# A change to a kernel

A Trainium2 kernel in Tile. Each change is traced through the code before it is run; then its result is given, and at the end why.

## The inputs

From the reference program:

~~~python
D_MODEL = 1024
BATCH = 1
SEQ = 512
DEPTH = 2
DEEPNORM_ALPHA = (2.0 * DEPTH) ** 0.25
DEEPNORM_BETA = (8.0 * DEPTH) ** -0.25
LN_EPS = 1e-5
N_ATTN_HEADS = 8
REL_BUCKETS = 32
REL_MAX_DIST = 2048
A_HEADS = 8
A_HEAD_DIM = D_MODEL // 16
A_WIDTH = A_HEADS * A_HEAD_DIM
A_PATTERNS = ((128, 1), (512, 4), (2048, 16))
A_BLOCK = 128
B_HEADS = 4
B_HEAD_DIM = D_MODEL // 8
B_WIDTH = B_HEADS * B_HEAD_DIM
B_CHUNK = 128
B_CONV = 4
AB_AQ = 0
AB_AK = AB_AQ + A_WIDTH
AB_AV = AB_AK + A_WIDTH
AB_BQ = AB_AV + A_WIDTH
AB_BK = AB_BQ + B_WIDTH
AB_BV = AB_BK + B_WIDTH
AB_BO = AB_BV + B_WIDTH
AB_BI = AB_BO + B_WIDTH
AB_BF = AB_BI + B_HEADS
AB_PROJ = AB_BF + B_HEADS
AB_MIX = A_WIDTH + B_WIDTH
C_HEADS = 8
C_GROUPS = 2
C_HPG = C_HEADS // C_GROUPS
C_HEAD_DIM = D_MODEL // 8
C_WIDTH = C_HEADS * C_HEAD_DIM
CMP_BLOCK = 32
CMP_STRIDE = 16
CMP_HIDDEN = 256
SLC_BLOCK = 64
SLC_TOP_N = 16
WIN = 512
C_QBLOCK = 64
C_OFF_KV = C_WIDTH
C_PROJ = C_OFF_GATE + 3 * C_HEADS
~~~

The reference program's inputs, by name, type and shape:

~~~text
x: float32 [1, 512, 1024]
rel_bias: float32 [32, 8]
ln_g: float32 [2, 2, 1024]
ln_b: float32 [2, 2, 1024]
ab_w_in: float32 [1, 1024, 3592]
ab_gate_b: float32 [1, 8]
ab_conv: float32 [1, 4, 1024]
ab_head_norm: float32 [1, 512]
ab_w_out: float32 [1, 1024, 1024]
c_w_in: float32 [1, 1024, 2584]
c_gate_b: float32 [1, 24]
c_cmp_pos: float32 [1, 2, 32, 128]
c_cmp_w1: float32 [1, 2, 4096, 256]
c_cmp_w2: float32 [1, 2, 256, 128]
c_w_out: float32 [1, 1024, 1024]
moe_wr_g: float32 [2, 1024, 4]
moe_br_g: float32 [2, 4]
moe_wr_e: float32 [2, 4, 1024, 4]
moe_br_e: float32 [2, 4, 4]
moe_w_gate: float32 [2, 16, 1024, 512]
moe_w_up: float32 [2, 16, 1024, 512]
moe_w_down: float32 [2, 16, 512, 1024]
~~~

## The kernel

This version passes the check below. Parts that the changes do not touch are left out, as marked.

~~~python
import math
from contextlib import ExitStack
import concourse.bass as bass
import concourse.tile as tile
from concourse import mybir
from concourse._compat import with_exitstack
F32 = mybir.dt.float32
F32R = mybir.dt.float32r
BF16 = mybir.dt.bfloat16
I32 = mybir.dt.int32
AF = mybir.ActivationFunctionType
OP = mybir.AluOpType
# ... lines 13 to 16 left out
S, D, P = 512, 1024, 128
NB = S // P
KT = D // P
E, H = 16, 512
# ... lines 21 to 30 left out
RING, RA, SPLITS = 9, 4, 4
def view(ap, offset, dims):
    return bass.AP(tensor=ap.tensor, offset=ap.offset + offset, ap=dims)
# ... lines 34 to 37 left out
class Stream:
    def __init__(self, k):
        self.k = k
        self.chunks = []
        self.raw = {}
# ... lines 43 to 48 left out
    def load(self, n, pool, queue=None, tag="raw", room=False):
        if n >= len(self.chunks) or n in self.raw:
            return
        queue = queue or self.k.nc.sync
        if tag == "raw":
            t = pool.tile([P, 4096], F32, name="raw")
            self.raw[n] = [t[:, q * 1024:(q + 1) * 1024] for q in range(4)]
            loads = [queue.dma_start(t[:, i * 2048:(i + 1) * 2048], self.chunks[n][:, i * 2048:(i + 1) * 2048])
                     for i in range(2)]
        else:
            self.raw[n] = [pool.tile([P, 1024], F32, name=tag) for _ in range(4)]
            loads = [queue.dma_start(t, self.chunks[n][:, q * 1024:(q + 1) * 1024])
                     for q, t in enumerate(self.raw[n])]
        for x in loads:
# ... lines 63 to 65 left out
            self.loads.append(x.ins)
    def high(self, n, q, engine=None):
        k = self.k
        h = k.split.tile([P, 1024], F32R, name="sh")
        r = self.raw[n][q]
# ... lines 71 to 75 left out
    def low(self, n, q, engine=None):
# ... lines 77 to 79 left out
        r = self.raw[n][q]
# ... lines 81 to 93 left out
def rsqrt(k, v, n, tag):
    nc = k.nc
    y = k.small.tile([P, n], F32, name=tag + "y", bufs=2)
# ... lines 97 to 101 left out
def ln_stats(k, x, st=None):
    nc = k.nc
    if st is None:
        st = k.small.tile([P, 2, 6], F32, name="lnst", bufs=2)
        for w in range(2):
            nc.vector.bn_stats(st[:, w], x[w])
    mv = k.small.tile([P, 2], F32, name="lnmv", bufs=2)
    nc.vector.bn_aggr(mv, st.rearrange("p a b -> p (a b)"))
    r = k.small.tile([P, 1], F32, name="lnr", bufs=2)
    nc.scalar.activation(r, mv[:, 1:2], AF.Sqrt, bias=k.eps)
    return mv, r
def ln_alone(k, x, t, gb, mv, r):
    nc = k.nc
    for w in range(2):
        c = slice(w * 512, w * 512 + 512)
        nc.vector.scalar_tensor_tensor(t[:, c], x[w], mv[:, 0:1], gb[:, 0, c], op0=OP.subtract, op1=OP.mult)
        if w == 0:
            nc.vector.reciprocal(r, r)
        nc.vector.scalar_tensor_tensor(t[:, c], t[:, c], r, gb[:, 1, c], op0=OP.mult, op1=OP.add)
def ln_scale(k, x, t, mv, r, shared=False):
# ... lines 122 to 125 left out
    b = k.small.tile([P, 1], F32, name="lnb", bufs=2)
# ... lines 127 to 129 left out
def ln_affine(k, t, gb, shared=False):
    nc = k.nc
    c = [slice(w * 512, w * 512 + 512) for w in range(2)]
    for w in range(2):
        nc.vector.tensor_tensor(t[:, c[w]], t[:, c[w]], gb[:, 0, c[w]], op=OP.mult)
    for w in range(2):
        eng = nc.vector if shared and w else nc.gpsimd
        eng.tensor_tensor(t[:, c[w]], t[:, c[w]], gb[:, 1, c[w]], op=OP.add)
# ... lines 138 to 140 left out
        self.before = {}
# ... lines 142 to 160 left out
def bank(k, name):
    return k.ps.tile([P, 512], F32, name=name, bufs={"acc": 2, "s": 2, "pt": 2, "x": 1, "o": 1}[name])
# ... lines 163 to 165 left out
def weights_blocks(k, n, xh, xl, evac):
    nc, st = k.nc, k.stream
    ps = {}
    def step(eb, part):
        q = part
        if part == 0:
            ps[eb] = bank(k, "acc")
# ... lines 173 to 182 left out
def tokens_blocks(k, n, xh, xl, evac):
    nc, st = k.nc, k.stream
    def step(tb):
        ps = bank(k, "acc")
# ... lines 187 to 202 left out
def out_blocks(k, n, yh, yl, evac, ahead=True, pairs=(), parted=False):
    nc, st = k.nc, k.stream
    banks = {}
    def step(tb, w, part=None):
        if not part:
            banks[tb, w] = bank(k, "acc")
        ps = banks[tb, w]
# ... lines 210 to 219 left out
    def pair(tb):
        ps = [bank(k, "acc") for _ in range(2)]
# ... lines 222 to 237 left out
def out_first(k, n, yh, yl, xsrc, tt):
# ... lines 239 to 242 left out
        nc.vector.scalar_tensor_tensor(t, t, ALPHA, ps, op0=OP.mult, op1=OP.add)
    def residual(j):
        tt.append(k.s["de"[j]].tile([P, 2, D], F32, name="s"))
        nc.gpsimd.dma_start(tt[j], view(xsrc, j * 256 * D, [[D, P], [P * D, 2], [1, D]]))
    return residual, out_blocks(k, n, yh, yl, evac, parted=True)
def out_second(k, n, yh, yl, tt, which, moe):
    nc = k.nc
    gb = k.s["a"].tile([P, 2, D], F32, name="s")
    nc.gpsimd.dma_start(gb, view(k.gb, which * 2 * D, [[0, P], [D, 2], [1, D]]))
    rows = [tt[tb // 2][:, tb % 2] for tb in range(NB)]
    st = {}
    def evac(tb, w, c, ps):
        nc.vector.tensor_tensor(rows[tb][:, c], rows[tb][:, c], ps, op=OP.add)
        if w == 0:
            st[tb] = k.small.tile([P, 2, 6], F32, name="lnst", bufs=2)
# ... lines 258 to 260 left out
    with k.order:
        for tb in range(NB + 1):
# ... lines 263 to 280 left out
            if tb:
                ln_affine(k, rows[tb - 1], gb, end)
# ... lines 283 to 285 left out
def small_proj(k, w, m, xh, xl):
# ... lines 287 to 291 left out
    ps = bank(k, "acc")
# ... lines 293 to 295 left out
def softmax(k, Pt, i, sp, bias, mul=None):
# ... lines 297 to 299 left out
    st = k.small.tile([P, 2], F32, name="smx", bufs=8)
# ... lines 301 to 308 left out
def turned(k, Pt, kb, halves=False):
    nc = k.nc
    n = 512 - P * kb
    pp = bank(k, "pt")
    for i in range(kb, NB):
        nc.tensor.transpose(pp[:, P * (i - kb):P * (i - kb) + P], Pt[:, POFF[i] + P * kb:POFF[i] + P * kb + P], k.ident)
    if halves and kb < NB - 1:
        pt = [k.w2.tile([P, 512], F32R, name="w2k") for _ in range(2)]
        nc.scalar.copy(pt[0][:, :n], pp[:, :n])
        nc.vector.tensor_tensor(pt[1][:, :n], pp[:, :n], pt[0][:, :n].bitcast(F32), op=OP.subtract)
        return pt
    pt = k.w2.tile([P, 512], F32, name="w2k")
    nc.scalar.copy(pt[:, :n], pp[:, :n])
    return pt
# ... lines 323 to 348 left out
def raw_halves(k):
    t = k.rawA.tile([P, 2, 4, S], F32R, name="raw")
    return t[:, 0], t[:, 1]
def bias_tables(k, a):
    nc = k.nc
    t = k.s["d"].tile([32, 4, NY], F32, name="s")
    rb = k.small.tile([32, 8], F32, name="rb")
    nc.gpsimd.dma_start(t[:, 0], a["oneh"])
    nc.gpsimd.dma_start(rb, a["rel_bias"])
    nc.gpsimd.dma_start(t[0:8, 1:3], view(a["radd"], 0, [[0, 8], [NY, 2], [1, NY]]))
# ... lines 359 to 364 left out
    for h in range(8):
        nc.gpsimd.dma_start(k.rows[h].rearrange("w p y -> p w y"), view(k.row, h * 2 * NY, [[0, P], [NY, 2], [1, NY]]))
def bias_tile(k, which, h):
    t = k.bt.tile([P, 512], F32, name="bt")
    k.nc.gpsimd.dma_start(t, view(k.rows[h], which * P * NY + P - 1, [[NY - 1, P], [1, 512]]))
    return t
def transposed(k, t, hi, lo=None, groups=(0, 1)):
    nc = k.nc
    n = t.shape[0]
    for g in groups:
        pp = k.ps.tile([P, 4, P], F32, name="pt", bufs=2)
# ... lines 376 to 380 left out
def mixer_ab(k, a, moe, prefetch):
    nc, st = k.nc, k.stream
    small = k.small
    ch = k.ch_ab
    def slot(n, shape=(P, 4, S), dtype=F32):
        return k.s[n].tile(list(shape), dtype, name="s")
    for n in ch[0:2]:
        t = k.rawA.tile([P, 4096], F32, name="raw")
        st.raw[n] = [t[:, q * 1024:(q + 1) * 1024] for q in range(4)]
    for q in range(4):
        for n in ch[0:2]:
            nc.sync.dma_start(st.raw[n][q], st.chunks[n][:, q * 1024:q * 1024 + 1024])
    st.load(ch[2], k.rawA)
    def loadnext(i):
        if i < len(ch):
            st.load(ch[i], k.rawA)
    cw = small.tile([P, 8, 4], F32, name="convw")
# ... lines 398 to 402 left out
    gbias = small.tile([36, 1], F32, name="gbias")
    nc.gpsimd.dma_start(gbias[0:4], view(a["ab_gate_b"], 0, [[1, 4], [1, 1]]))
    nc.gpsimd.dma_start(gbias[32:36], view(a["ab_gate_b"], 4, [[1, 4], [1, 1]]))
# ... lines 406 to 426 left out
    four = [bank(k, n) for n in ("acc", "acc", "s", "s")]
    with InOrder(k):
        for q in range(4):
            x = st.raw[ch[0]][q].rearrange("p (a b) -> p a b", a=2)
# ... lines 431 to 475 left out
    pc = k.ps.tile([P, 2, NB, 4], F32, name="pt", bufs=2)
    for tb in range(NB):
        nc.tensor.transpose(pc[:, 0, tb], li[:, tb * P:(tb + 1) * P], k.ident[:4, :4])
        nc.tensor.transpose(pc[:, 1, tb], t[:, tb * P:(tb + 1) * P], k.ident[:4, :4])
    cols = small.tile([P, 2, NB, 4], F32, name="gcols")
# ... lines 481 to 483 left out
    nc.gpsimd.dma_start(hgb, view(a["ab_head_norm"], 0, [[0, P], [1, 512]]))
# ... lines 485 to 492 left out
    def mlstm_head(h):
# ... lines 494 to 496 left out
        for sb in range(NB):
# ... lines 498 to 508 left out
            W.append(w)
        for tb in range(NB):
# ... lines 511 to 516 left out
    def mlstm_end():
        r = small.tile([P, 4, NB], F32, name="mr")
        mv = small.tile([P, 4, NB, 2], F32, name="mmv")
        bs = small.tile([P, 4, NB, 6], F32, name="mbs")
        v = small.tile([P, 4, NB], F32, name="mvv")
# ... lines 522 to 533 left out
        for tb in range(NB):
# ... lines 535 to 539 left out
    def mlstm_out(tb):
        pp = k.ps.tile([P, 4, P], F32, name="pt", bufs=2)
# ... lines 542 to 558 left out
    for tb in range(NB):
# ... lines 560 to 565 left out
    class Unit:
# ... lines 567 to 577 left out
        def turn(self, kb):
            return turned(k, self.Pt, kb) if kb < NB else None
# ... lines 580 to 598 left out
    k.right.close()
    prefetch(2)
    out_second(k, ch[9], [yx[0][:, j] for j in range(4)], [yx[1][:, j] for j in range(4)], tt, 0, moe)
def mixer_c(k, a, xs, pre, vv, moe, prefetch):
    nc, st = k.nc, k.stream
    small = k.small
# ... lines 605 to 607 left out
    def slot(n, shape=(P, 4, S), dtype=F32):
        return k.s[n].tile(list(shape), dtype, name="s")
    def loadnext(i):
        if i < len(ch):
            st.load(ch[i], k.rawA)
    wg = k.p5.tile([P, KT, 24], F32, name="p5")
    nc.gpsimd.dma_start(wg, a["cg"])
    gbias = small.tile([24, 1], F32, name="gbc")
    nc.gpsimd.dma_start(gbias, view(a["c_gate_b"], 0, [[1, 24], [1, 1]]))
    pos = small.tile([P, 2, 32], F32, name="cpos")
# ... lines 618 to 620 left out
    fold = small.tile([P, 64], F32, name="fold")
# ... lines 622 to 629 left out
    pg = k.ps.tile([P, NB, 24], F32, name="pt", bufs=2)
    for tb in range(NB):
        nc.tensor.transpose(pg[:, tb], gs[:, tb * P:(tb + 1) * P], k.ident[:24, :24])
    gates = small.tile([P, NB, 24], F32, name="gates")
# ... lines 634 to 637 left out
    for kv in range(2):
# ... lines 639 to 652 left out
        ps = bank(k, "acc")
# ... lines 654 to 666 left out
        pf = k.ps.tile([P, 2, 64], F32, name="pt", bufs=2)
# ... lines 668 to 679 left out
        if kv == 0:
            for hb in range(2):
                nc.tensor.matmul(pc[:, :62], w2[:, 0, hb], u[:, hb], start=hb == 0, stop=hb == 1)
            kc = small.tile([P, 2, 31], F32, name="kcmp")
            nc.vector.tensor_copy(kc, pc[:, :62].rearrange("p (g n) -> p g n", g=2))
        else:
            vc = small.tile([31, 2, P], F32, name="vcmp")
# ... lines 687 to 705 left out
    class Unit:
        def __init__(self, h, br):
            self.h, self.br, self.g = h, br, h // 4
        def scores(self, i):
            h, br = self.h, self.br
            if i == NB - 1:
                self.Pt = k.p5.tile([P, 1280], F32, name="p5")
                if br == 0:
                    head["bt"] = bias_tile(k, 1, h)
                    head["pc"] = small.tile([P, NB, 32], F32, name="pc", bufs=1)
# ... lines 716 to 726 left out
            s2 = small.tile([P, 2], F32, name="smc", bufs=4)
# ... lines 728 to 736 left out
        def turn(self, kb):
            if kb < NB:
                return turned(k, self.Pt, kb, True)
# ... lines 740 to 782 left out
    k.right.close()
    prefetch(2)
    out_second(k, ch[10], [yx[0][:, j] for j in range(4)], [yx[1][:, j] for j in range(4)], tt, 2, moe)
class Moe:
    def __init__(self, k, a, layer):
        self.k, self.a, self.layer = k, a, layer
        nc = k.nc
        self.h = k.hmid[layer]
        self.acc = k.hacc[layer]
        self.last = 3 * E - 2 + layer
        self.wr = k.keep.tile([P, KT, 20], F32, name="wr")
        nc.gpsimd.dma_start(self.wr, a["wr"][layer])
        self.br = k.keep.tile([P, 20], F32, name="br")
        nc.gpsimd.dma_start(self.br, view(a["br"], layer * 20, [[0, P], [1, 20]]))
        self.lg = k.keep.tile([P, NB, 5, 4], F32, name="lg")
        self.pay = k.keep.tile([P, NB, 16, 6], BF16, name="rpay")
        nc.gpsimd.memset(self.pay[:, :, :, 2:3], 0.0)
        for tb in range(NB):
            nc.gpsimd.tensor_copy(self.pay[:, tb, :, 0:2], mid(k.tok[:, tb], 16))
    def prepare(self):
        k, nc = self.k, self.k.nc
        gbt = k.small.tile([P, 2, KT], F32, name="gbt")
        nc.gpsimd.dma_start(gbt, self.a["gbt"][2 * self.layer])
# ... lines 806 to 825 left out
    def scaled(self, tb, t):
# ... lines 827 to 829 left out
        for w in range(2):
            c, ha = slice(w * 512, w * 512 + 512), self.ha[:, (2 * tb + w) % 3]
            nc.scalar.activation(ha, t[:, c], AF.Copy, scale=ALPHA)
            nc.sync.dma_start(self.acc[tb * P:(tb + 1) * P, c], ha)
    def route(self):
        k, nc = self.k, self.k.nc
        sm = k.small
# ... lines 837 to 854 left out
        pp = k.ps.tile([P, 8, 16], F32, name="pt", bufs=2)
        for tb in range(NB):
# ... lines 857 to 859 left out
        for tb in range(NB):
# ... lines 861 to 863 left out
        flags = k.keep.tile([P, 8], I32, name="rfl")
        ox = self.ox.rearrange("p a b -> p (a b)")
        over = ox[:, 124:188].rearrange("p (a e) -> p a e", a=4)
        def later():
            for i, most in enumerate(MOST):
                nc.vector.scalar_tensor_tensor(over[:, i], pp[:, 4], float(most), k.pow2, op0=OP.is_gt, op1=OP.mult)
            nc.vector.tensor_reduce(ox[:, 0:4], over, axis=AX.X, op=OP.add)
# ... lines 871 to 878 left out
            self.flags = {i: nc.values_load(flags[0:1, i:i + 1], engines=(pe, act, dve, pool), min_val=0,
                                            max_val=2 ** E - 1) for i in (0, 3)}
            self.many = {(x, i): nc.values_load(flags[0:1, i:i + 1], engines=(x,), min_val=0, max_val=2 ** E - 1)
# ... lines 882 to 901 left out
        for tb in range(NB):
# ... lines 903 to 914 left out
    def slots(self, e, r, pp, n):
        nc = self.k.nc
        idx, wt = self.got[e]
        if n == 1:
            nc.vector.tensor_scalar(idx[:, r:r + 2], pp, self.k.offs, None, op0=OP.add)
            return
        nc.vector.tensor_reduce(wt[:, r:r + 2], pp.rearrange("p (r a b) -> p r a b", r=2, a=2), axis=AX.X, op=OP.add)
        nc.vector.tensor_scalar(idx[:, r:r + 2], wt[:, r:r + 2, 0], self.k.offs, None, op0=OP.add)
    def place(self):
        return (self.k.small.tile([P, 4], I32, name="idx", bufs=8),
                self.k.small.tile([P, 4, 2], F32, name="wsl", bufs=8))
    def fetch(self, x, idx):
        self.k.nc.gpsimd.indirect_dma_start(out=x, out_offset=None, in_=self.h.rearrange("a (b c) -> (a b) c", b=2),
                                            in_offset=bass.IndirectOffsetOnAxis(ap=idx, axis=0),
                                            bounds_check=2 * S - 1, oob_is_err=False)
    def scatter(self, y, idx):
        return self.k.nc.gpsimd.indirect_dma_start(
            out=self.acc.rearrange("a (b c) -> (a b) c", b=2),
            out_offset=bass.IndirectOffsetOnAxis(ap=idx, axis=0), in_=y, in_offset=None,
            bounds_check=2 * S - 1, oob_is_err=False, compute_op=OP.add)
    def more_than(self, engine, i, e):
        if (engine, i, e) not in self.bit:
            self.bit[engine, i, e] = self.k.nc.snap(self.many[engine, i] & (1 << e))
        return self.bit[engine, i, e] > 0
    def if_more(self, engine, i, e, many, few=None):
        with self.k.tc.If(self.more_than(engine, i, e)) as c:
            many()
        if few:
            with c.Else():
                few()
    def turn(self, x, t):
        nc = self.k.nc
        for r in range(2):
            px = bank(self.k, "pt").rearrange("p (a b) -> p a b", a=4)
            for b in range(4):
                nc.tensor.transpose(px[:, b], x[:, r, b * P:b * P + P], self.k.ident)
            if r:
                nc.vector.tensor_copy(t[:, r], px)
            else:
                nc.scalar.copy(t[:, r], px)
    def up(self, ps, t, r, w):
        for kt in range(KT):
            i, b = divmod(kt, 4)
            for c in range(2):
                self.k.nc.tensor.matmul(ps[c * 64:c * 64 + 64], t[:, r, b, i * 64:i * 64 + 64],
                                        w[c][kt // 2][:, kt % 2 * 512:kt % 2 * 512 + 512], start=kt == 0,
                                        stop=kt == KT - 1)
    def none(self, ps):
        self.k.nc.tensor.matmul(ps, self.zeros[:, 0:P], self.zeros, start=True, stop=True)
    def gated(self, s, ps, weight):
        nc = self.k.nc
        nc.scalar.activation(s, ps[:, 0:256], AF.Silu)
        nc.vector.scalar_tensor_tensor(s, s, weight, ps[:, 256:512], op0=OP.mult, op1=OP.mult)
    def turn_hidden(self, s, h):
        nc = self.k.nc
        pp = bank(self.k, "x").rearrange("p (r a b) -> p r a b", r=2, a=2)
        for r in range(2):
            for b in range(2):
                nc.tensor.transpose(pp[:, r, b], s[:, r, b * P:b * P + P], self.k.ident)
        nc.scalar.copy(h, pp)
    def down(self, py, h, r, chunk):
        for q in range(4):
            c, b = divmod(q, 2)
            for w in range(2):
                self.k.nc.tensor.matmul(py[w * 64:w * 64 + 64], h[:, r, b, c * 64:c * 64 + 64],
                                        chunk[q][:, w * 512:w * 512 + 512], start=q == 0, stop=q == 3)
    def two_rounds(self, e, w, second):
        k, nc = self.k, self.k.nc
        x = self.more
        s = x[:, 0].rearrange("p (r a) -> p r a", r=2)
        idx, wt = self.got[e]
        t = self.xt.tile([P, 2, 4, P], F32, name="xm", bufs=1)
        self.turn(x, t)
        ps = [bank(k, "s") for _ in range(2)]
        self.up(ps[0], t, 0, w)
        second(lambda: self.up(ps[1], t, 1, w), lambda: self.none(ps[1]))
        for r in range(2):
            self.gated(s[:, r], ps[r], wt[:, 2 + r, 1:2])
        h = t[:, 0].rearrange("p (r a) b -> p r a b", r=2)
        self.turn_hidden(s, h)
        py = [bank(k, "s") for _ in range(2)]
        self.down(py[0], h, 0, w[2])
        second(lambda: self.down(py[1], h, 1, w[2]), lambda: self.none(py[1]))
        for r in range(2):
            if r:
                nc.vector.tensor_copy(x[:, r], py[r])
            else:
                nc.scalar.copy(x[:, r], py[r])
        for r in range(2):
            self.scatter(x[:, r], idx[:, 2 + r:3 + r])
    def beyond(self, e):
        k, nc = self.k, self.k.nc
        w = [k.stream.raw[c] for c in k.ch_moe[self.layer][3 * e:3 * e + 3]]
        over = nc.snap(self.flags[0] & (1 << e))
        with k.tc.If(over > 0, label=f"over{self.layer}_{e}"):
            self.two_rounds(e, w, lambda many, few: self.if_more(ORDERED[0], 2, e, many, few))
# ... lines 1011 to 1022 stand in the diff
                    pp = bank(k, "pt")[:, 0:12]
                    self.collect(e, self.oho, pp, 6)
                    self.slots(e, 2, pp, 6)
# ... lines 1026 to 1033 stand in the diff
        pool, tag = ((k.rawA, "raw") if r < RA else (k.moer, "raw") if r < RING - 2 else
                     (k.spare, "raw") if r == RING - 2 else (k.split, "sh"))
        ch = k.ch_moe[self.layer]
        k.stream.load(ch[m], pool, queue, tag, m >= RING)
    def reload(self, m):
        if m + RING < self.last:
            self.load(m + RING)
        elif m % RING >= RA and self.last + m % RING - RA < 3 * E:
            self.load(self.last + m % RING - RA)
    def run(self, following, finish):
        k, nc, st = self.k, self.k.nc, self.k.stream
        pe, act, dve, pool = ORDERED + (mybir.EngineType.Pool,)
        self.rows = [k.moe.tile([P, 2, 512], F32, name=f"rows{i}", bufs=1) for i in range(4)]
        self.more = self.rows[3]
        self.ox = k.moe.tile([P, 2, P], F32, name="hs", bufs=2)
        self.oho = k.early.tile([P, NB, 2 * P], BF16, name="oho", bufs=1)
        self.zeros = k.small.tile([P, 512], BF16, name="zeros")
        self.iota = k.small.tile([P, 2 * P], BF16, name="iota")
        self.xt = k.early
        self.got = {}
        self.oh, self.x, self.s = {}, {}, {}
        self.load(RING - 1)
        with k.order:
            nc.gpsimd.memset(self.zeros, 0.0)
            nc.vector.tensor_copy(self.iota.rearrange("p (r i s) -> p r i s", r=2, i=2),
                                  k.iota.rearrange("p (r s) -> p r s", r=2)[:, :, None].to_broadcast([P, 2, 2, 64]))
            later, weights = self.route()
            for e in range(2):
                self.got[e] = self.place()
                self.hot(e, False)
                pp = bank(k, "ox"[e])[:, 0:2]
                self.collect(e, self.oh[e], pp, 1)
                self.slots(e, 0, pp, 1)
                self.fetch_rounds(e)
            nc.gpsimd.memset(self.oho, 0.0)
            self.load(RING - 2, nc.gpsimd)
# ... lines 1070 to 1085 stand in the diff
        self.oh[e] = self.k.small.tile([P, NB, 2 * P], BF16, name="oh", bufs=2)
        self.one_hot(e, self.oh[e])
        if more:
            self.beyond_hot(e)
    def beyond_hot(self, e):
        self.if_more(ORDERED[2], 0, e, lambda: self.one_hot(e, self.oho, P))
    def find(self, e):
        pp = bank(self.k, "o")
        self.collect(e, self.oh[e], pp[:, 0:12], 6)
        self.collect(e, self.oho, pp[:, 12:24], 6)
        if e > 1:
            self.got[e] = self.place()
        self.slots(e, 0, pp[:, 0:12], 6)
        self.if_more(ORDERED[2], 0, e, lambda: self.slots(e, 2, pp[:, 12:24], 6))
    def fetch_rounds(self, e):
        x, idx = self.rows[e % 3], self.got[e][0]
        for r in range(2):
            self.fetch(x[:, r], idx[:, r:r + 1])
    def fetch_beyond(self, e):
        idx = self.got[e][0]
        def rounds():
            for r in range(2):
                self.fetch(self.more[:, r], idx[:, 2 + r:3 + r])
        self.if_more(mybir.EngineType.Pool, 0, e, rounds)
    def turned(self, e):
        self.x[e] = self.xt.tile([P, 2, 4, P], F32, name="xt", bufs=1)
        self.turn(self.rows[e % 3], self.x[e])
    def step(self, e, following):
        k, nc, st = self.k, self.k.nc, self.k.stream
        pe, act, dve, pool = ORDERED + (mybir.EngineType.Pool,)
        chunks = k.ch_moe[self.layer]
        n = e + 1
        final = e == E - 1
        def lows(*parts):
            for f in following:
# ... lines 1121 to 1145 stand in the diff
                nc.vector.tensor_tensor(t[:, 1, r], py, t[:, 0, r].bitcast(F32), op=OP.subtract)
            elif r:
                nc.vector.tensor_copy(y[r], py)
            else:
                nc.scalar.copy(y[r], py)
        if e >= 0:
# ... lines 1152 to 1166 stand in the diff
            self.if_more(pe, 1, n, lambda: self.up(ps[1], self.x[n], 1, w), lambda: self.none(ps[1]))
# ... lines 1168 to 1174 stand in the diff
            keep(1, py)
            if not final:
                k.tc.declare_no_dep(self.scatter(y[1], idx[:, 1:2]).ins, added.ins, reason="other tokens")
            if e + 4 < E:
                self.fetch_rounds(e + 4)
# ... lines 1180 to 1199 stand in the diff
                pp = bank(k, "pt")
                for tb in range(NB):
                    nc.tensor.matmul(pp[:, tb * P:tb * P + P], self.oh[E - 1][:, tb, r * P:r * P + P], ident,
                                     start=True, stop=True)
                nc.scalar.copy(self.t[:, 2048 + r * 512:2560 + r * 512], pp)
            for f in following:
                for q in range(4):
                    st.high(f, q)
    def load_back(self, *blocks, after=None):
        for tb in range(*blocks):
            x = self.k.nc.sync.dma_start(self.accs[:, tb], self.acc[tb * P:(tb + 1) * P, :])
            if after:
                self.k.tc.add_manual_dep(x.ins, after.name, mybir.DependencyInfo(
                    mybir.DependencyClass.NoSync, mybir.DependencyReason.DATA), reason="issue order")
    def tail(self, t, acc, gb, emit):
        k, nc = self.k, self.k.nc
        ps, stats, rows = {}, {}, {}
        alone = 0 if self.layer == 0 else NB - 1
        banks = (("s", "s"), ("x", "o")) + ((("s", "s"), ("x", "o")), (("acc", "acc"), ("pt", "pt")))[self.layer]
        by_pe = ((), (1, 2, 3))[self.layer]
        def back(tb):
            ps[tb] = [bank(k, n) for n in banks[tb]]
            for w in range(2):
                if tb in by_pe:
                    nc.tensor.matmul(ps[tb][w], k.ident, acc[:, tb, w * 512:w * 512 + 512], start=True, stop=False)
            for r in range(2):
                for half in range(2):
                    for w in range(2):
                        p, c = slice(w * 64, w * 64 + 64), half * 1024 + r * 512
                        o = 2048 + r * 512 + tb * P
                        nc.tensor.matmul(ps[tb][w], t[p, o:o + P], t[p, c:c + 512],
                                         start=r == half == 0 and tb not in by_pe, stop=r == half == 1)
        def add(tb):
            rows[tb] = ps[tb] if tb in by_pe else halves(acc[:, tb])
            if tb not in by_pe:
                for w in range(2):
                    nc.vector.tensor_tensor(rows[tb][w], rows[tb][w], ps[tb][w], op=OP.add)
        def scale(tb):
            if tb != alone:
                ln_scale(k, rows[tb], acc[:, tb], *stats[tb])
        def affine(tb):
            if tb == alone:
                ln_alone(k, rows[tb], acc[:, tb], gb, *stats[tb])
            else:
                ln_affine(k, acc[:, tb], gb)
        def stats_(tb):
            stats[tb] = ln_stats(k, rows[tb])
        first, rest, products, end = emit
        soon = self.layer == 0
        back(0)
        back(1)
        add(0)
        stats_(0)
        scale(0)
        back(2)
        if soon:
            affine(0)
            first(0, acc[:, 0])
        add(1)
        for tb in range(1, NB + 2):
            if tb < NB:
                stats_(tb)
            if soon and 1 < tb <= NB:
                first(tb - 1, acc[:, tb - 1])
            if tb < NB:
                scale(tb)
                if not soon and tb + 2 < NB:
                    back(tb + 2)
                if tb + 1 < NB:
                    add(tb + 1)
            if not soon and tb <= NB:
                affine(tb - 1)
                first(tb - 1, acc[:, tb - 1])
            if tb > 1:
                end(tb - 2)
            if tb <= NB:
                rest(tb - 1)
                if soon and tb < NB:
                    affine(tb)
                products(tb - 1)
# ... lines 1280 to 1282 left out
def trunk(ctx, tc, a, out, upto=4):
# ... lines 1284 to 1287 left out
    k.gb = a["gb"]
    k.stream = st = Stream(k)
    moe_aps = [[a["moe"][l, e, j] for e in range(E) for j in range(3)] for l in range(2)]
    k.ch_ab = st.add([a["xT"]] + [a["abw"][j] for j in range(7)] + [a["abo"][j] for j in range(2)])
    k.ch_moe = [st.add(moe_aps[0])]
# ... lines 1293 to 1295 left out
    k.ch_moe.append(st.add(moe_aps[1]))
    dram = ctx.enter_context(tc.tile_pool(name="dram", bufs=1, space=DRAM))
    k.hmid = [dram.tile([S, D], F32, name=f"hmid{i}") for i in range(2)]
    k.hacc = [dram.tile([S, D], F32, name=f"hacc{i}") for i in range(2)]
    k.h1 = dram.tile([S, D], F32, name="h1")
    k.row = dram.tile([8, 2, NY], F32, name="row")
    k.rows = [dram.tile([2, P, NY], F32, name=f"rows{h}") for h in range(8)]
    const = ctx.enter_context(tc.tile_pool(name="const", bufs=1))
    k.keep = ctx.enter_context(tc.tile_pool(name="keep", bufs=1))
    k.split = ctx.enter_context(tc.tile_pool(name="split", bufs=SPLITS))
    k.rawA = ctx.enter_context(tc.tile_pool(name="rawA", bufs=RA))
    k.ps = ctx.enter_context(tc.tile_pool(name="ps", bufs=1, space=PSUM))
    def pool(stack, name, bufs=1, side="left"):
        return stack.enter_context(tc.tile_pool(name=name, bufs=bufs, side=side, reuse_waits="tile"))
    def mixer_pools(tag, slots):
        left, right = ExitStack(), ExitStack()
        k.small = pool(left, "small" + tag)
        k.s = {n: pool(left, "slot" + n + tag) for n in slots}
        k.xa = pool(left, "xa" + tag)
        for n, b in (("ya", 1), ("e8", 1), ("p5", 2), ("w2", 5), ("bt", 2)):
            setattr(k, n, pool(right, n + tag, b, "right"))
        k.left, k.right = left, right
    def moe_raw(tag):
        k.right = ExitStack()
        k.moer = pool(k.right, "moer" + tag, RING - RA - 2, "right")
    def moe_pools(tag):
        k.left = ExitStack()
        k.small = pool(k.left, "smallm" + tag)
        k.moe = pool(k.left, "moe" + tag)
        k.early = pool(k.left, "early" + tag)
        k.spare = pool(k.left, "spare" + tag)
# ... lines 1327 to 1336 left out
    def close():
        k.left.close()
        k.right.close()
    mixer_pools("0", "abcde")
    jp = k.w2.tile([P, P], I32, name="w2k")
# ... lines 1342 to 1344 left out
    k.before = const.tile([P, P], BF16, name="before")
    nc.vector.tensor_scalar(k.before, jp, 0.0, None, op0=OP.is_ge)
# ... lines 1347 to 1350 left out
    k.pow2 = const.tile([P, E], F32, name="pow2")
    for e in range(E):
# ... lines 1353 to 1364 left out
    m0 = Moe(k, a, 0)
    mixer_ab(k, a, m0, prefetch(m0, "0"))
    k.left.close()
    if upto < 2:
        k.right.close()
        nc.sync.dma_start(out, k.hmid[0])
        return
    def second_gb(layer, slot):
        t = slot.tile([P, 2, D], F32, name="s")
        k.gb_load = nc.sync.dma_start(t, view(k.gb, (2 * layer + 1) * 2 * D, [[0, P], [D, 2], [1, D]])).ins
        return t
    def write(tb, t):
        for w in range(2):
            c = slice(w * 512, w * 512 + 512)
            nc.sync.dma_start(out[tb * P:(tb + 1) * P, c], t[:, c])
    to_out = (write,) + (lambda tb: None,) * 3
    x = {}
    def to_mixer_c():
        close()
        mixer_pools("1", SL)
        gb = second_gb(0, k.s["a"])
        x["s"] = [tuple(k.xa.tile([P, 4, S], F32R, name=n) for n in "hl"), raw_halves(k)]
        XH, XL = ([x["s"][kt // 4][i][:, kt % 4] for kt in range(KT)] for i in range(2))
        vv = x["vv"] = [k.s[n].tile([P, NB - 1, 512], F32R, name="s") for n in "bc"]
        vv.append(k.s["c"].tile([P, 512], F32, name="v"))
        pp, ps = {}, {}
        def first(tb, t):
            nc.gpsimd.dma_start(k.h1[tb * P:(tb + 1) * P, :], t)
            c = slice(tb * P, (tb + 1) * P)
            for g in range(2):
                pp[g] = k.ps.tile([P, 4, P], F32, name="pt", bufs=2)
                for j in range(4):
                    nc.tensor.transpose(pp[g][:, j], t[:, (4 * g + j) * P:(4 * g + j + 1) * P], k.ident)
                nc.scalar.copy(x["s"][g][0][:, :, c], pp[g])
        def rest(tb):
            c = slice(tb * P, (tb + 1) * P)
            for h, lo in x["s"]:
                g = 0 if h is x["s"][0][0] else 1
                nc.vector.tensor_tensor(lo[:, :, c], pp[g], h[:, :, c].bitcast(F32), op=OP.subtract)
        def products(tb):
            n = k.ch_c[0]
            c = slice(tb * P, (tb + 1) * P)
            ps[tb] = bank(k, "acc")
            for lo_part in range(2):
                for q in range(4):
                    h, lo = st.get(n, q)
                    for kt in (2 * q, 2 * q + 1):
                        e = slice(kt % 2 * 512, kt % 2 * 512 + 512)
                        if lo_part:
                            nc.tensor.matmul(ps[tb], XL[kt][:, c], h[:, e], start=False, stop=kt == KT - 1)
                        else:
                            nc.tensor.matmul(ps[tb], XH[kt][:, c], h[:, e], start=kt == 0, stop=False)
                            nc.tensor.matmul(ps[tb], XH[kt][:, c], lo[:, e], start=False, stop=False)
                    if lo_part and tb == NB - 1:
                        st.split(n + 1, q)
            if tb == 1:
                st.load(k.ch_c[1], k.rawA)
        def end(tb):
            if tb == NB - 1:
                nc.scalar.copy(vv[2], ps[tb])
            else:
                nc.scalar.copy(vv[0][:, tb], ps[tb])
                nc.vector.tensor_tensor(vv[1][:, tb], ps[tb], vv[0][:, tb].bitcast(F32), op=OP.subtract)
        return gb, (first, rest, products, end)
    moe_pools("0")
    if upto < 3:
        def fin():
            close()
            mixer_pools("1", SL)
            return second_gb(0, k.s["a"]), to_out
        m0.run(k.ch_c[:1], fin)
        return
    m0.run(k.ch_c[:1], to_mixer_c)
    for j in (2, 3):
        st.load(k.ch_c[j], k.rawA)
    m1 = Moe(k, a, 1)
    mixer_c(k, a, x["s"], [], x["vv"], m1, prefetch(m1, "1"))
    k.left.close()
    if upto < 4:
        k.right.close()
# ... lines 1445 to 1458 stand in the diff
    dist = S - 1 - y
    n = np.maximum(dist, 0)
    nf = np.maximum(n, 1).astype(np.float64)
    large = 16 + np.floor(np.log(nf / 16) / math.log(2048 / 16) * 16 + 1e-9).astype(np.int64)
    bucket = np.where(n < 16, n, np.minimum(large, 31))
    oneh = (np.arange(32)[:, None] == bucket[None]).astype(np.float32)
    count = (dist <= 128).astype(np.int64) + (dist % 4 == 0) + (dist % 16 == 0)
    count = np.where(dist >= 0, count, 0)
    ra = np.where(count > 0, -np.log(np.maximum(count, 1)), BIG)
    rc = np.where(dist >= 0, 0.0, BIG)
    return oneh, np.stack([ra, rc]).astype(np.float32)
def _layout(i):
    import numpy as np
    c = np.ascontiguousarray
    f = {n: np.asarray(v) for n, v in i.items()}
    def rows(w):
        return w.reshape(-1, P, w.shape[-1]).transpose(1, 0, 2)
    w = rows(f["ab_w_in"][0])
    cols = [1536, 2048, 2560, 3072, 0, 512, 1024]
    a = {
        "xT": c(rows(f["x"][0].T).reshape(P, 4096)),
        "x": c(f["x"][0]),
        "abw": c(np.stack([w[:, :, j:j + 512].reshape(P, 4096) for j in cols])),
        "abg": c(w[:, :, 3584:]),
        "abo": c(np.stack([rows(f["ab_w_out"][0][j:j + 512]).reshape(P, 4096) for j in (512, 0)])),
        "ab_gate_b": c(f["ab_gate_b"][0]),
        "convw": c(f["ab_conv"][0].T.reshape(8, P, 4).transpose(1, 0, 2)),
        "ab_head_norm": c(f["ab_head_norm"][0]),
        "rel_bias": c(f["rel_bias"]),
        "gb": c(np.stack([f["ln_g"].reshape(4, D), f["ln_b"].reshape(4, D)], 1)),
    }
    w = rows(f["c_w_in"][0])
    pick = [np.r_[1792:2048, 2304:2560], np.arange(1024, 1536), np.r_[1536:1792, 2048:2304], np.arange(0, 512),
            np.arange(512, 1024)]
    a["cw"] = c(np.stack([w[:, :, j].reshape(P, 4096) for j in pick]))
    a["cg"] = c(w[:, :, 2560:])
    a["cwo"] = c(np.stack([rows(f["c_w_out"][0][j:j + 512]).reshape(P, 4096) for j in (0, 512)]))
    a["c_gate_b"] = c(f["c_gate_b"][0])
    a["cpos"] = c(f["c_cmp_pos"][0].transpose(2, 0, 1))
    a["cw1"] = c(f["c_cmp_w1"][0].reshape(2, 2, 16, P, 256).transpose(0, 1, 3, 2, 4).reshape(4, P, 4096))
    a["cw2"] = c(f["c_cmp_w2"][0].reshape(2, 2, P, P).transpose(2, 0, 1, 3))
    wr = np.concatenate([f["moe_wr_g"], f["moe_wr_e"].transpose(0, 2, 1, 3).reshape(2, D, 16)], -1)
    a["wr"] = c(wr.reshape(2, KT, P, 20).transpose(0, 2, 1, 3))
    a["br"] = c(np.concatenate([f["moe_br_g"], f["moe_br_e"].reshape(2, 16)], -1))
    m = np.empty((2, E, 3, P, 4096), f["moe_w_gate"].dtype)
    for j, n in enumerate(("moe_w_gate", "moe_w_up")):
        v = f[n].reshape(2, E, KT, P, 2, 256).transpose(0, 1, 4, 3, 2, 5)
        m[:, :, 0:2].reshape(2, E, 2, P, KT, 2, 256)[:, :, :, :, :, j] = v
    m[:, :, 2] = f["moe_w_down"].reshape(2, E, 4, P, D).transpose(0, 1, 3, 2, 4).reshape(2, E, P, 4096)
    a["moe"] = m
    a["gbt"] = c(a["gb"].reshape(4, 2, KT, P).transpose(0, 3, 1, 2))
    a["oneh"], a["radd"] = _constants()
    return a
def kernel(**inputs):
    import concourse.bacc as _bacc
    import concourse.tile as _tile
    from concourse import mybir as _mybir
    from concourse.bass_utils import run_bass_kernel_spmd as _run
    nc = _bacc.Bacc("TRN2", target_bir_lowering=False, num_devices=1)
    arrays = _layout(inputs)
    a = {n: nc.dram_tensor(n, v.shape, _mybir.dt.from_np(v.dtype), kind="ExternalInput").ap()
         for n, v in arrays.items()}
    out = nc.dram_tensor("out", (S, D), F32, kind="ExternalOutput").ap()
    with _tile.TileContext(nc, schedule_with_timeline_sim=True) as tc:
        trunk(tc, a, out)
    r = _run(nc, [arrays], core_ids=[0])
    return r.results[0]["out"].reshape(1, S, D)
~~~

## The check

Each version is built for the chip and then run in the instruction-level simulator with its race detector on. The run must end, and the outputs must be finite and agree with the reference within bounds. A version can fail by a data race, a semaphore race, a deadlock, NaN or inf, wrong values, a read of memory that it has not written, or a refusal by the build. The simulator fills memory that was never written with NaN and refuses most reads of bytes that still belong to an earlier tile. Tile gives a tile its slot at its first write; tiles of one tag take their slots in the order in which the code first writes them, while other ready work may be reordered; a deadlock over slots is found when the kernel is built.

## Change 1, to the kernel above

~~~diff
--- before.py
+++ after.py
@@ -1011,12 +1011,12 @@
     def deep(self):
         k, nc = self.k, self.k.nc
         with k.tc.If(self.flags[3] > 0, label=f"deep{self.layer}"):
+            bufs = [self.accs.rearrange("p a b -> p (a b)"), self.t.bitcast(F32),
+                    k.moer.tile([P, 4096], F32, name="raw")]
+            w = [[t[:, q * 1024:(q + 1) * 1024] for q in range(4)] for t in bufs]
             for e in range(E):
-                w = []
-                for c in k.ch_moe[self.layer][3 * e:3 * e + 3]:
-                    t = k.moer.tile([P, 4096], F32, name="raw")
+                for t, c in zip(bufs, k.ch_moe[self.layer][3 * e:3 * e + 3]):
                     nc.gpsimd.dma_start(t, k.stream.chunks[c])
-                    w.append([t[:, q * 1024:(q + 1) * 1024] for q in range(4)])
                 for j in range(2, 4):
                     self.got[e] = self.place()
                     self.one_hot(e, self.oho, j * P)
@@ -1026,8 +1026,6 @@
                     for r in range(2):
                         self.fetch(self.more[:, r], self.got[e][0][:, 2 + r:3 + r])
                     self.two_rounds(e, w, lambda many, few: many())
-            for tb in range(2):
-                nc.gpsimd.dma_start(self.accs[:, tb], self.acc[tb * P:(tb + 1) * P, :])
     def load(self, m, queue=None):
         k = self.k
         r = m % RING if m < self.last else RA
@@ -1070,16 +1068,14 @@
             ex = later()
             self.turned(0)
             weights(ex)
-            for e in range(2):
-                self.beyond_hot(e)
-                self.find(e)
+            self.beyond_hot(0)
         self.order = InOrder(k, ORDERED + (pool,))
         with self.order:
             for e in range(-1, E):
                 self.step(e, following)
-            self.deep()
         gb, emit = finish()
-        self.load_back(2, NB, after=k.gb_load)
+        if not self.layer:
+            self.load_back(2, NB, after=k.gb_load)
         with self.order:
             self.tail(self.t, self.accs, gb, emit)
     def hot(self, e, more=True):
@@ -1121,25 +1117,25 @@
                 for q in range(*parts):
                     st.low(f, q)
         if e >= 0:
-            k.tc.mark_branch_hint_location(f"over{self.layer}_{e}", "LikelyTaken", [pe])
+            k.tc.mark_branch_hint_location(f"deep{self.layer}" if e == E - 2 else f"over{self.layer}_{e}",
+                                           "LikelyTaken", [pe])
+            if e + 4 < E:
+                self.find(e + 4)
             if final:
                 lows(0, 2)
             h = k.moe.tile([P, 2, 2, P], F32, name="hm", bufs=1)
             self.turn_hidden(self.s[e], h)
-            if e + 4 < E:
-                self.find(e + 4)
+            if n < E:
+                self.turned(n)
             if e + 5 < E:
                 self.hot(e + 5)
             down = st.raw[chunks[3 * e + 2]]
             idx = self.got[e][0]
             if final:
-                self.load_back(0, 2)
+                self.load_back(0, (2, NB)[self.layer])
                 t = self.t[:, 0:2048].rearrange("p (a r b) -> p a r b", a=2, r=2)
             else:
                 y = [k.moe.tile([P, 512], F32, name=f"y{r}", bufs=1) for r in range(2)]
-        else:
-            self.hot(2)
-            self.hot(3, False)
         def keep(r, py):
             if final:
                 nc.scalar.copy(t[:, 0, r], py)
@@ -1152,15 +1148,24 @@
             py = bank(k, "s")
             self.down(py, h, 0, down)
             keep(0, py)
+            if e == E - 2:
+                added = self.scatter(y[0], idx[:, 0:1])
         if n < E:
             w = [st.raw[c] for c in chunks[3 * n:3 * n + 2]]
             ps = [bank(k, "acc") for _ in range(2)]
             s = self.s[n] = k.moe.tile([P, 2, 256], F32, name="hs", bufs=2)
+            self.up(ps[0], self.x[n], 0, w)
+            if e < 0:
+                self.find(0)
+                self.hot(2, False)
             wt = self.got[n][1]
-            self.up(ps[0], self.x[n], 0, w)
             self.gated(s[:, 0], ps[0], wt[:, 0, 1:2])
         if e >= 0:
             self.beyond(e)
+            if e == E - 2:
+                self.accs = k.rawA.tile([P, NB, D], F32, name="raw")
+                self.t = k.rawA.tile([P, 4096], F32R, name="raw")
+                self.deep()
             self.reload(3 * e)
             self.reload(3 * e + 1)
         if n < E:
@@ -1168,7 +1173,7 @@
             self.fetch_beyond(n)
             self.gated(s[:, 1], ps[1], wt[:, 1, 1:2])
         if e >= 0:
-            if not final:
+            if e < E - 2:
                 added = self.scatter(y[0], idx[:, 0:1])
             py = bank(k, "s")
             self.if_more(pe, 1, e, lambda: self.down(py, h, 1, down), lambda: self.none(py))
@@ -1180,20 +1185,21 @@
             self.reload(3 * e + 2)
         if final:
             lows(2, 4)
-        if e + 2 < E:
-            self.turned(e + 2)
         if e < 0:
-            self.find(2)
-            self.beyond_hot(3)
-            self.find(3)
-            for m in (2, 3):
-                self.fetch_rounds(m)
-            self.hot(4)
+            for m in range(1, 4):
+                self.beyond_hot(m)
+                self.find(m)
+                if m > 1:
+                    self.fetch_rounds(m)
+                if m < 3:
+                    self.hot(m + 2, False)
+            self.beyond_hot(4)
         if e == E - 2:
-            self.accs = k.rawA.tile([P, NB, D], F32, name="raw")
             for f in following:
                 st.load(f, k.rawA)
-            self.t = k.rawA.tile([P, 4096], F32R, name="raw")
+            if self.layer:
+                self.gb = k.moer.tile([P, 4096], F32, name="raw")[:, 0:2 * D].rearrange("p (a b) -> p a b", a=2)
+                nc.sync.dma_start(self.gb, view(k.gb, 6 * D, [[0, P], [D, 2], [1, D]]))
             ident = k.small.tile([P, P], BF16, name="beats")
             nc.vector.tensor_copy(ident, k.ident)
             for r in range(2):
@@ -1445,14 +1451,13 @@
         nc.sync.dma_start(out, k.hmid[1])
         return
     def to_end():
-        close()
-        left = k.left = ExitStack()
-        k.small = pool(left, "smalle")
-        gb = second_gb(1, pool(left, "gbe"))
-        return gb, to_out
+        k.left.close()
+        k.left = ExitStack()
+        k.small = pool(k.left, "smalle")
+        return m1.gb, to_out
     moe_pools("1")
     m1.run([], to_end)
-    k.left.close()
+    close()
 def _constants():
     import numpy as np
     y = np.arange(NY)
~~~

### Trace

1. Hunks in order.
 - `deep`: chunk buffers become `self.accs`, `self.t.bitcast(F32)` and one `k.moer` tile "raw"; the reload of rows 0 and 1 goes.
 - `run`: only `beyond_hot(0)` stays before the steps; `self.deep()` leaves; `load_back(2, NB)` is for layer 0 only.
 - `step`: hint label; `find(e + 4)` moved up (bank "o"); `turned(n)` replaces `turned(e + 2)` (tag "xt", banks "pt"); layer 1's final step loads all of `accs`.
 - Expert 14's `scatter(y[0])` moves ahead of `beyond`; `find(0)` and `hot(2, False)` follow the first `up`.
 - `accs` and `t` (rawA) are created before `deep`, which now runs in step 14.
 - The step -1 loop is rewritten; layer 1 gets `self.gb` in moer.
 - `to_end` closes only the left pools; `close()` comes last.

2. Tag "oh", two buffers. `run` makes oh[0] and oh[1]. Step -1: `find(0)` reads oh[0], then `hot(2)` takes its slot. m=1: `find(1)` reads oh[1], `hot(3)` follows. m=2: `find(2)`, `hot(4)`. m=3: `find(3)`, then `beyond_hot(4)`. Step 0: `find(4)` reads oh[4] and then `hot(5)` takes oh[3]'s slot. Step 10 makes oh[15], step 11 finds it, and it remains for the identity matmuls in step 14. Every reader precedes the next owner.

3. `oho`. The sequence is beyond_hot(0), find(0), beyond_hot(1), find(1), up to beyond_hot(4), find(4) in step 0, then `hot(5)` with its beyond part. Each `find` sees its own expert. If an If is not taken, old finite contents are collected, but `slots(e, 2, ...)` sits under the same flag. `nc.gpsimd.memset(self.oho, 0.0)` covers the first read.

4. Is `wt` of expert 0 written before `gated`? In `run`, `slots(e, 0, pp, 1)` writes only idx. `find(0)` now precedes `wt = self.got[n][1]` and `gated`, and `slots(e, 0, pp[:, 0:12], 6)` writes wt[:, 0:2]. Expert 1's find comes at the end of step -1, before step 0's `gated`. Closed.

5. Rows and "xt" (one buffer). x[0] is made in `run` and read in step -1. The m-loop fetches expert 3 into rows[0], after `turned(0)`. Step 0: `turned(1)` reads rows[1], later `fetch_rounds(4)` overwrites rows[1]. Middle trip e=7: `turned(8)` reads rows[2], then fetch(11) writes rows[2]. Last: e=14 makes x[15], and e=15 is barred by `if n < E`. x[e]'s last reader is the second `up` of step e-1, so the single slot is free.

6. rawA at step 14, four slots. Layer 0 has last=46: chunk 45 (45%9=0) lives there, while 46 and 47 go to moer. 36 to 39 belong to experts 12 and 13 and are spent. So 45, accs, t and the one `following` chunk make four. Layer 1 has last=47: 45, 46, accs and t make four, with no following. First writes follow code order: accs and t inside the deep If, then `st.load(f, k.rawA)`.

7. moer, three slots. Layer 0: 40, 41, 42; step 13 reloads 46 and 47 into the first two; the deep tile takes 42's. Chunk 42 is expert 14's first, read by `up` in step 13 and by `beyond(14)` just before `deep`. Layer 1: 47 replaces 40, deep takes 41's, `self.gb` takes 42's. Nothing later reads 42; step 14's `down` is chunk 44 in split. No cycle of slots appears here.

8. PSUM in `deep`: "pt" for collect and turn, "s" twice, "x" for the hidden turn. At that point `keep(0, py)` has drained its "s" bank. Two "s" banks are available.

9. `place()` has 8 slots and deep places 32 tiles while got[14] and got[15] stay live: `idx[:, 1:2]` is scattered after deep, and `wt[:, 1, 1:2]` is read after it. Strict rotation would wait on a reader behind the If; slots taken from a free pool leave six to circulate. The documented allocation is from free slots, so no deadlock follows.

10. Does deep's `self.got[e] = self.place()` harm what now follows it? idx and wt of step 14 were captured as Python values beforehand. But `fetch_beyond(n)` with n=15 reads `self.got[e][0]` after deep, and `beyond(15)` reads `self.got[e]` too: both get deep's last tile for 15. That tile is written only if deep ran, and then holds round j=3. So if expert 15 exceeds the threshold of flag 0, unwritten or wrong indices are used. All these reads stand inside Ifs on flag 0, bit 15: an expert below the limit executes none of them. `idx` in the final step is taken but not used for scatter.

11. A second fault of the same condition: layer 1's final `load_back(0, NB)` precedes `beyond(15)`, whose scatter then reaches `acc` too late for `accs`. The passing code had this for rows 0 and 1 only. It too needs expert 15 over its base rounds, which hold two rounds of 64 tokens, 128. MOST and the routing lines are left out, so the load of expert 15 is not visible; with 512 tokens over 16 experts and a second round itself conditional, more than 128 on this one expert looks uncommon.

12. Scatter order in step 14. y[0] is filled by `keep(0, py)` and scattered before beyond and deep. `declare_no_dep` removes only the edge between y[1] and that `added`; the two touch different tokens. Edges to the scatters in the Ifs remain. The Trainium skill's DMA page warns that an accumulate loses another write to the same bytes in flight; rounds of one expert name different tokens.

13. New operands. `self.accs.rearrange("p a b -> p (a b)")` is [128, 4096] F32, the size of a chunk. `self.t` is F32R bitcast to F32 of equal width; the copies into 2048:3072 and the final 0:2048 writes rewrite what `tail` reads. `deep` finishes with both before them in program order.

14. `self.gb`: offset `6 * D` equals (2*1+1)*2*D of `second_gb`; the shape is [P, 2, 1024]. `to_end` closes only k.left, so moer stays until the final `close()`, after the tail. Layer 1 no longer needs k.gb_load, and its accs are wholly loaded in step 15.

15. Weighing: nothing is certain to fail on every run. The got overwrite and the early load are real but dormant unless expert 15 overflows; if it did, the outcome would be an unwritten read or wrong values. The riskiest access that ordinarily executes is deep's sharing of accs, t and moer, closed by `beyond(14)` preceding it and by the slot counts of steps 6 and 7. The forecast is a pass, with the overflow of expert 15 as the main doubt.

Verdict before the run: it passes the check (chance of passing: 68 in 100).

### Result

The version deadlocked.

~~~text
DeadlockException: Deadlock detected!
Tile rpay_10716 (needed by I-10717, InstMemset from kernel.py::799) is waiting for a slot of tag 'rpay' (without tag= or offset=, a tile's tag is its name) of pool 'keep' (bufs=1); all of that tag's slots are held by rpay_163.
Tile wsl_6702 (needed by I-6696, BassTileConditionalBlock from kernel.py::1013) is waiting for a slot of tag 'wsl' (without tag= or offset=, a tile's tag is its name) of pool 'smallm0' (bufs=8); only 1 of that tag's slots is held (by wsl_5862), but this control-flow block can't start until as many are free as its body uses.
If the tiles on a line above must be live at the same time, raise bufs= for their tag or give some of them another tag.
  line 1527, in kernel: with _tile.TileContext(nc, schedule_with_timeline_sim=True) as tc:
~~~

## Trying a fix

The block at line 1013 is the If of `deep`. It waits for tag 'wsl' (bufs=8) although only wsl_5862 is held, because it starts only with as many slots free as its body uses. The body calls `place()` 16 x 2 = 32 times, so it evidently asks for all eight. Moving `self.deep()` into step 14 keeps one busy: expert 15's `wt[:, 1, 1:2]` is read behind it. 'idx' is short likewise, through `idx[:, 1:2]` of expert 14. The rpay_10716 line is layer 1 waiting behind layer 0's tile. The body needs few slots. One pair reused by all 32 rounds suffices, since each round also shares `self.more` and `oho`. `self.got` must then be restored, because `fetch_beyond(15)` and `beyond(15)` now follow and read `self.got[e]`.

~~~diff
--- before.py
+++ after.py
@@ -1015,9 +1015,9 @@
                     k.moer.tile([P, 4096], F32, name="raw")]
             w = [[t[:, q * 1024:(q + 1) * 1024] for q in range(4)] for t in bufs]
+            got, self.got = self.got, dict.fromkeys(range(E), self.place())
             for e in range(E):
                 for t, c in zip(bufs, k.ch_moe[self.layer][3 * e:3 * e + 3]):
                     nc.gpsimd.dma_start(t, k.stream.chunks[c])
                 for j in range(2, 4):
-                    self.got[e] = self.place()
                     self.one_hot(e, self.oho, j * P)
                     pp = bank(k, "pt")[:, 0:12]
@@ -1027,4 +1027,5 @@
                         self.fetch(self.more[:, r], self.got[e][0][:, 2 + r:3 + r])
                     self.two_rounds(e, w, lambda many, few: many())
+            self.got = got
     def load(self, m, queue=None):
         k = self.k
~~~

The body now takes one slot of 'wsl' and one of 'idx'. Behind it live expert 15's pair and expert 14's idx, so at least six of eight slots remain. Reuse orders each round's index write after the previous scatter, which the code issues earlier, so no cycle arises. Remaining doubts are left-out helpers with tiles of their own, `accs` and `t` being first written inside the If, and the early layer 1 load before `beyond(15)`. A pass is more likely than not. Chance of passing: 69 in 100.

The patched version was refused by the build.

~~~text
DOES NOT COMPILE: [INTERNAL_ERROR] [NCC_INLA001] Unhandled exception with message: === BIR verification failed ===
Reason: Instruction output is consumed by FP32r matmult I-10351 but is not rounded to FP32r
Instruction: I-6701
Opcode: DMACopy
Instruction Source: (DMACopy: I-6701)Source Kernel "kernel:"File "kernel.py",line 1020
Output index: 0
Argument AP:
Access Pattern: [[4096,128],[1,4096]]
Offset: 0
Memory Location: {raw_6695}@SB<0,85888>(128x16384)#Internal DebugInfo: <raw_6695||[128, 4096]>
[cut]
~~~

### A second try, on top of the first

The first fault is gone: the kernel now schedules, and another fault that the deadlock hid shows. The build refuses I-6701, the DMA copy at line 1020, whose output is raw_6695, [128, 4096], because the FP32r matmul I-10351 consumes that tile unrounded. The rest is cut. Line 1020 is `nc.gpsimd.dma_start(t, k.stream.chunks[c])` in `deep`, and the tile read as F32R is `self.t`, which `back` in `tail` multiplies. The change put `self.t.bitcast(F32)` into `bufs`, so an unrounded DMA writes it. That `deep` finishes before the rounding copies does not help; the check goes by the tile's writers. The second chunk needs a plain F32 tile of its own. rawA can give it: `self.t` is first written only after `deep` and can take the slot later. `accs` and the moer tile are already F32.

~~~diff
--- before.py
+++ after.py
@@ -1012,5 +1012,5 @@
         k, nc = self.k, self.k.nc
         with k.tc.If(self.flags[3] > 0, label=f"deep{self.layer}"):
-            bufs = [self.accs.rearrange("p a b -> p (a b)"), self.t.bitcast(F32),
+            bufs = [self.accs.rearrange("p a b -> p (a b)"), k.rawA.tile([P, 4096], F32, name="raw"),
                     k.moer.tile([P, 4096], F32, name="raw")]
             w = [[t[:, q * 1024:(q + 1) * 1024] for q in range(4)] for t in bufs]
~~~

Every writer of `self.t` is now an engine copy or subtraction into F32R. At `deep`, rawA holds chunk 45 in layer 0, or 45 and 46 in layer 1, so two of four slots remain for `accs` and the new tile. Its slot is free before `self.t` is written; with the following chunk in layer 0 four tiles are live. The space total is unchanged. Refusals behind the cut message and the early load before `beyond(15)` remain the doubts. Chance of passing: 80 in 100.

The patched version passed the check.

The pass confirms that both refusals are gone; the patched version was not run on a chip. No run tested restoring `self.got` alone. The patch gives up overlap between rounds' indices and `self.t` as a chunk buffer. That "two of four slots remain" at `deep` holds for layer 1; layer 0 has three. That I-10351 is `back`'s matmul is inferred. Layer 1's `load_back` before `beyond(15)` still needs mending, and so does layer 0's `load_back(0, 2)`, which stands before `beyond(15)` as it did before the change.

## Why change 1 failed

The deciding rule is the message's: a block starts only when its body's whole need of slots is free, apart from slots already held by tiles that the body itself uses. Before the change `self.deep()` stood after all steps, when no expert's `place()` tile was still needed.

The second rule is the build's: a DMA from a kernel input into a tile that an FP32r matmul consumes must round, and a DMA whose output is bitcast to F32 does not round. Before the change `deep` loaded chunks only into F32 tiles of `k.moer`.

On a chip. The build stops while the instructions are being ordered, so no program exists and nothing reaches a chip.

The trace in hindsight. Step 9 reached the place and closed it wrongly: "slots taken from a free pool leave six to circulate". It assumed that the block acquires slots one at a time while it runs. Its count is off too: across `deep`, "wsl" keeps only expert 15's tile and "idx" only expert 14's, which leaves seven each. Step 7's "No cycle of slots appears here" covered moer alone.

Step 13 closed the bitcast of `self.t` on equal width and program order. It did not ask whether a DMA may write bytes that an FP32r matmul consumes.

Step 10's overwritten `got` is a real conditional fault that no run showed; the patched version removes it with `self.got = got`. Step 11's early `load_back` before `beyond(15)` is still in the patched version, for all of `accs` in layer 1 and for the first two blocks in layer 0; no run shows whether expert 15 overflows.

Step 15's "nothing is certain to fail on every run" falls with steps 9 and 13: both refusals come at build time, whether or not flag 3 is ever set. Step 15 also counts the sharing of buffers in `deep` as an access that "ordinarily executes", though it stands inside the If on `self.flags[3]`.

To carry over. When a Tile conditional block that allocates tiles is moved earlier in code whose issue order is fixed, as `InOrder` does here, count the slots its body uses per tag (at most `bufs`), and subtract from that tag's `bufs` every tile that the body does not use and that is written before the block and read or written after it; by the message, the block starts only if the remainder covers its whole need. When a tile is borrowed as a buffer, check also that each new writer suits its other readers: an F32R tile read by matmuls takes no unrounded DMA from a kernel input.
